# A change to a kernel

A Trainium2 kernel in Tile for eight cores. Each change is traced through the code before it is run; then its result is given, and at the end why.

## The inputs

From the reference program:

~~~python
D_MODEL = 1024
BATCH = 1
SEQ = 512
DEPTH = 1
GRID_W = 64
D_CONV = 512
CONV_K = 31
NA_HEADS = 8
NA_HEAD_DIM = 64
D_NA = NA_HEADS * NA_HEAD_DIM
D_IN = 2 * D_CONV + 3 * D_NA
D_MIX = D_CONV + D_NA
WIN_H = 8
WIN_W = 16
QB = WIN_W
KBW = 2 * WIN_W
N_COL_BLOCKS = GRID_W // QB
N_EXPERTS = 32
TOP_K = 4
D_FF = D_MODEL
SWIGLU_LIMIT = 7.0
SWIGLU_ALPHA = 1.702
MOE_BLOCK = 128
EPS = 1e-5
kernel_name = "hybrid_conformer_conv_natten2d_moe_encoder"
_drawn_inputs = setup_float32
def setup_float32(seed: int = 0) -> dict:
    key = jax.random.key(0)
    ks = jax.random.split(key, 22)
    def nrm(k, shape, scale):
        return jax.random.normal(k, shape, jnp.float32) * scale
    return {
        "x": nrm(ks[0], (BATCH, SEQ, D_MODEL), 1.0),
        "g_mix": 1.0 + nrm(ks[1], (DEPTH, D_MODEL), 0.02),
        "w_in": nrm(ks[2], (DEPTH, D_MODEL, D_IN), D_MODEL ** -0.5),
        "b_in": nrm(ks[3], (DEPTH, D_IN), 0.01),
        "conv_w": nrm(ks[4], (DEPTH, CONV_K, D_CONV), CONV_K ** -0.5),
        "conv_b": nrm(ks[5], (DEPTH, D_CONV), 0.01),
        "ln_g": 1.0 + nrm(ks[6], (DEPTH, D_CONV), 0.02),
        "ln_b": nrm(ks[7], (DEPTH, D_CONV), 0.01),
        "rpb": nrm(ks[8], (DEPTH, NA_HEADS, 2 * WIN_H - 1, 2 * WIN_W - 1), 0.02),
        "w_out": nrm(ks[9], (DEPTH, D_MIX, D_MODEL), D_MIX ** -0.5),
        "b_out": nrm(ks[10], (DEPTH, D_MODEL), 0.01),
        "g_ffn": 1.0 + nrm(ks[11], (DEPTH, D_MODEL), 0.02),
        "w_router": nrm(ks[12], (DEPTH, D_MODEL, N_EXPERTS), D_MODEL ** -0.5),
        "b_router": nrm(ks[13], (DEPTH, N_EXPERTS), 0.01),
        "w_gate": nrm(ks[14], (DEPTH, N_EXPERTS, D_MODEL, D_FF), D_MODEL ** -0.5),
        "b_gate": nrm(ks[15], (DEPTH, N_EXPERTS, D_FF), 0.01),
        "w_up": nrm(ks[16], (DEPTH, N_EXPERTS, D_MODEL, D_FF), D_MODEL ** -0.5),
        "b_up": nrm(ks[17], (DEPTH, N_EXPERTS, D_FF), 0.01),
        "w_down": nrm(ks[18], (DEPTH, N_EXPERTS, D_FF, D_MODEL), D_FF ** -0.5),
        "b_down": nrm(ks[19], (DEPTH, N_EXPERTS, D_MODEL), 0.01),
        "g_final": 1.0 + nrm(ks[20], (D_MODEL,), 0.02),
    }
def setup_float32(seed=0):
    import zlib
    import numpy as np
    out = dict(_drawn_inputs(seed))
    spreads = {}
    factors = {'ln_b': 4.794,
     'rpb': 4.608,
     'b_gate': 8.0,
     'b_up': 8.0,
     'b_down': 8.0,
     'g_final': 8.702,
     'b_in': 2.667}
    for name, (base, spread) in spreads.items():
        noise = np.random.default_rng([zlib.crc32(name.encode()), seed]).standard_normal(out[name].shape)
        drawn = base * np.exp(spread * noise) if base else spread * noise
        out[name] = __import__('jax').numpy.asarray(drawn.astype(out[name].dtype))
    for name, factor in factors.items():
        out[name] = (out[name] * factor).astype(out[name].dtype)
    return out
def setup_inputs():
    return {k: jnp.asarray(v).astype(jnp.bfloat16) for k, v in setup_float32(0).items()}
~~~

## The kernel

This version passes the check below. Parts that the changes do not touch are left out, as marked.

~~~python
import numpy as np
import ml_dtypes
import concourse.bass as bass
from concourse import mybir
F32 = mybir.dt.float32
BF = mybir.dt.bfloat16
I32 = mybir.dt.int32
ACT = mybir.ActivationFunctionType
ALU = mybir.AluOpType
AX = mybir.AxisListType
GROUPS = [list(range(8))]
CORES = ("core_a", "core_b", "hbm")
EPS = 1e-5
START = (0, 8, 24, 32)
def input_shard_spec():
    return {
        "conv_w": (None, None, CORES),
        "conv_b": (None, CORES),
        "rpb": (None, CORES, None, None),
        "w_gate": (None, CORES, None, None),
        "b_gate": (None, CORES, None),
        "w_up": (None, CORES, None, None),
        "b_up": (None, CORES, None),
        "w_down": (None, CORES, None, None),
    }
def _consts():
# ... lines 27 to 29 left out
    iota = np.tile(np.arange(128, dtype=np.float32) - 256, (128, 1))
# ... lines 31 to 38 left out
    b16 = np.tile(np.eye(16, dtype=np.float32), (8, 1))
    mk = masks.transpose(1, 0, 2).reshape(128, 96)
    return np.concatenate([idn, anti, tri, iota, mk, b16], 1).astype(ml_dtypes.bfloat16)
def kernel(tc, ins, outs):
# ... lines 43 to 48 left out
    with (
# ... lines 50 to 52 left out
        tc.tile_pool(name="dp", bufs=1, space=bass.MemoryType.DRAM) as dp,
    ):
        pp_cm = tc.psum_pool(name="pp", bufs=8)
        pp = pp_cm.__enter__()
        def ps(shape, dt=F32):
            return pp.tile(shape, dt, name="ps", tag="ps")
        c71 = cp.tile([1, 1], F32, name="c71")
        nc.vector.memset(c71[:], 71.0)
        nhalf = cp.tile([128, 4], F32, name="nhalf")
        nc.gpsimd.memset(nhalf[:], -0.5)
        def rsqrt_col(ap):
            nc.gpsimd.tensor_tensor(out=ap, in0=ap, in1=nhalf[0:ap.shape[0], 0:ap.shape[1]], op=ALU.pow)
        x_sb = wk.tile([128, 4, 1024], BF, name="x_sb", tag="b8", bufs=3)
        cst = cp.tile([128, 624], BF, name="cst")
# ... lines 67 to 71 left out
        ones_t = cp.tile([128, 128], BF, name="ones")
        ones = ones_t[:]
        id2_t = cp.tile([128, 64], BF, name="id2")
        id2 = id2_t[:]
        sel = cp.tile([128, 4, 64], BF, name="sel")
        junk = wk.tile([128, 1024], BF, name="junk")
# ... lines 78 to 85 left out
        w_in = wk.tile([128, 8, 5, 64], BF, name="w_in", tag="b5", bufs=2)
# ... lines 87 to 90 left out
        gmg = cp.tile([128, 8], BF, name="gmg")
        nc.scalar.dma_start(out=gmg[:], in_=ins["g_mix"].rearrange("o (p k) -> p (o k)", k=8))
        vr = cp.tile([16, 128], BF, name="vr")
# ... lines 94 to 97 left out
        cwr = cp.tile([32, 128], BF, name="cwr")
        rpad = dp.tile([16, padrow], BF, name="rpad")
        rsb = cp.tile([16, padrow], BF, name="rsb")
# ... lines 101 to 106 left out
        onef = cp.tile([128, 128], F32, name="onef")
        nc.gpsimd.memset(onef[:], 1.0)
        nc.gpsimd.memset(ones, 1.0)
        onb = cp.tile([128, 128], BF, name="onb")
        nc.gpsimd.memset(onb[:], 1.0 / 512)
        U = wk.tile([128, 544], BF, name="U", tag="b1", bufs=6)
        nc.gpsimd.memset(U[:], 0.0)
        toep = cp.tile([128, 8, padrow], BF, name="toep")
# ... lines 115 to 119 left out
        rows = cp.tile([33, 1024], BF, name="rows")
        bout = rows[0:1]
        w_rt = cp.tile([128, 8, 32], BF, name="w_rt")
        b_rt = cp.tile([64, 32], BF, name="b_rt")
        bgu = cp.tile([72, 128], BF, name="bgu")
        b_dn = cp.tile([48, 1024], BF, name="b_dn")
        nc.vector.memset(b_dn[:], 0.0)
        gfin = cp.tile([64, 1024], BF, name="gfin")
# ... lines 128 to 138 left out
        SYNC = mybir.DependencyInfo(mybir.DependencyClass.Sync, mybir.DependencyReason.DATA)
        NOSYNC = mybir.DependencyInfo(mybir.DependencyClass.NoSync, mybir.DependencyReason.DATA)
        pieces, stream = [], []
        def queue_half(nm, src_, hh, quarters=False):
            t = wp.tile([128, 8, 512], BF, name=nm, tag="w")
            if quarters:
                for c in range(2):
                    for q in range(2):
                        c0 = 512 * hh + 256 * c
                        pieces.append((t[:, 4 * q:4 * q + 4, 256 * c:256 * c + 256], src_[:, 4 * q:4 * q + 4, c0:c0 + 256]))
                return t
            for q in range(4):
                pieces.append((t[:, 2 * q:2 * q + 2, :], src_[:, 2 * q:2 * q + 2, 512 * hh:512 * hh + 512]))
            return t
        def pump(n, after=None):
            for o_, i_ in pieces[:n]:
                d = nc.sync.dma_start(out=o_, in_=i_)
                depth = 4 if len(stream) > 12 else 7
                if len(stream) >= depth:
                    tc.add_manual_dep(d.ins, stream[-depth].ins.name, SYNC, reason="bound the pieces in flight")
                if stream:
                    tc.add_manual_dep(d.ins, stream[-1].ins.name, NOSYNC, reason="pieces in order")
                if after is not None:
                    tc.add_manual_dep(d.ins, after.ins.name, SYNC, reason="leave the queues to the exchange")
# ... lines 163 to 171 left out
        for hh in range(2):
            t = wp.tile([128, 8, 512], BF, name="w_out", tag="w")
# ... lines 174 to 180 left out
        def queue_gu(e):
            wgu[e] = [[queue_half(f"w{i}", wv_[e][i], b) for i in range(2)] for b in range(2)]
        def queue_d(e):
            wdn[e] = [queue_half("wd", wv_[e][2], b) for b in range(2)]
# ... lines 185 to 193 left out
        warm = cp.tile([128, 256], BF, name="warm")
# ... lines 195 to 200 left out
        idf = cp.tile([128, 128], F32, name="idf")
# ... lines 202 to 204 left out
        gmf = cp.tile([128, 8], F32, name="gmf")
        nc.vector.tensor_copy(out=gmf[:], in_=gmg[:])
        ssq = cp.tile([128, 4], F32, name="ssq")
        rst = cp.tile([128, 4], F32, name="rst")
        junk2 = wk.tile([128, 1024], BF, name="junk2", tag="b2", bufs=8)
        xT = wk.tile([128, 8, 512], BF, name="xT", tag="b8", bufs=3)
        wh = wk.tile([128, 8, 5, 64], BF, name="wh", tag="b5", bufs=2)
        wl = wk.tile([128, 8, 128], BF, name="wl", tag="b2", bufs=8)
# ... lines 213 to 227 left out
        cwh = cp.tile([128, 32], F32, name="cwh")
# ... lines 229 to 232 left out
        dg = wk.tile([128, 16, 2, 64], BF, name="dg", tag="b4", bufs=3)
        for hh in range(2):
            t_ = nc.gpsimd.tensor_tensor(out=dg[:, 8 * hh:8 * hh + 8], in0=id2.unsqueeze(1).unsqueeze(1).broadcast_to([128, 8, 2, 64]),
                                    in1=cwh[:].rearrange("p (h j) -> p j h", h=2)[:, 8 * hh:8 * hh + 8].unsqueeze(3).broadcast_to([128, 8, 2, 64]), op=ALU.mult)
            tc.add_manual_dep(t_.ins, rs_done.ins.name, SYNC, reason="token scales first")
# ... lines 238 to 242 left out
        rsh = cp.tile([128, 2, 4], BF, name="rsh")
        rsh32 = cp.tile([128, 2, 4], F32, name="rsh32")
# ... lines 245 to 247 left out
        diag = wk.tile([128, 2, 4, 128], BF, name="diag", tag="b2", bufs=8)
# ... lines 249 to 262 left out
        rsb_ = wk.tile([128, 512], F32, name="rs_b", tag="b2", bufs=8)
        nc.scalar.copy(rsb_[:], prs[:])
        nc.tensor.transpose(pcol[:, 0:16], vr[:], cst[0:16, 0:16])
        colv = cp.tile([128, 16], F32, name="colv")
        t_ = nc.vector.tensor_copy(out=colv[:], in_=pcol[:, 0:16])
        tc.add_manual_dep(t_.ins, wl_done.ins.name, SYNC, reason="weights first")
# ... lines 269 to 275 left out
        ag = wk.tile([128, 512], F32, name="ag", tag="b2", bufs=8)
        nc.vector.tensor_tensor(out=ag[:], in0=pag[:], in1=rsb_[:], op=ALU.mult)
        th = wk.tile([64, 512], F32, name="th", tag="b2", bufs=8)
        nc.scalar.activation(out=th[:], in_=ag[64:128], func=ACT.Tanh, bias=colv[64:128, 9:10], scale=0.5)
        a_sb = wk.tile([64, 512], F32, name="a_sb", tag="b2", bufs=8)
# ... lines 281 to 283 left out
        qk = wk.tile([128, 512], F32, name="qk", tag="b2", bufs=8)
        nc.vector.tensor_tensor(out=qk[:], in0=pqk[:], in1=rsb_[:], op=ALU.mult)
        nc.vector.tensor_tensor(out=U[64:128, 15:527], in0=th[:], in1=U[0:64, 15:527], op=ALU.subtract)
        qT = wk.tile([64, 512], BF, name="qT", tag="b1", bufs=6)
        kT = wk.tile([64, 512], BF, name="kT", tag="b1", bufs=6)
        nc.scalar.activation(out=qT[:].rearrange("p (n i q) -> p n i q", n=4, q=16), in_=qk[0:64, :].rearrange("p (i n q) -> p n i q", n=4, q=16), func=ACT.Identity, bias=colv[0:64, 10:11], scale=0.125)
        nc.vector.tensor_scalar(out=kT[:], in0=qk[64:128, :], scalar1=colv[64:128, 11:12], scalar2=None, op0=ALU.add)
        v32 = wk.tile([64, 512], F32, name="v32", tag="b2", bufs=8)
        nc.vector.tensor_tensor(out=v32[:], in0=pvt[:], in1=rsb_[0:64], op=ALU.mult)
        vT = wk.tile([64, 4, 8, 32], BF, name="vT", tag="b2", bufs=8)
# ... lines 294 to 299 left out
        bias = cp.tile([128, 3, 8, 32], BF, name="bias")
# ... lines 301 to 303 left out
        yx = wk.tile([128, 4, 4, 256], BF, name="yx", tag="b8", bufs=3)
        yz = nc.gpsimd.memset(yx[:], 0.0)
        tc.add_manual_dep(yz.ins, bias_done.ins.name, SYNC, reason="not needed early")
        sz = nc.gpsimd.memset(sel[:], 0.0)
        tc.add_manual_dep(sz.ins, yz.ins.name, NOSYNC, reason="not needed early")
        for n in range(4):
            nc.gpsimd.tensor_copy(out=sel[:, n, 16 * n:16 * n + 16], in_=cst[:, 608:624])
        ms = wk.tile([128, 4, 64], BF, name="ms")
        negm = cp.tile([128, 4], F32, name="negm")
        rsum = cp.tile([128, 4], F32, name="rsum")
        rinv = cp.tile([128, 4], F32, name="rinv")
        kv = kT[:].rearrange("p (i c) -> p i c", c=64)
        p_sb = wk.tile([128, 4, 256], BF, name="p_sb", tag="b2", bufs=8)
        pT_sb = wk.tile([128, 4, 2, 128], BF, name="pT_sb", tag="b2", bufs=8)
        v_sb = wk.tile([128, 8, 64], BF, name="v_sb", tag="b1", bufs=6)
        vTf = vT[:].rearrange("p n r c -> p (n r c)")
        pcv, pcx = ps([128, 512]), ps([128, 16])
        def conv_taps(lo, hi):
            for j in range(lo, hi):
                w_ = dg[:, j].rearrange("p h c -> p (h c)")
                nc.tensor.matmul(pcv[:], lhsT=w_, rhs=U[:, j:j + 512], start=j == 0, stop=j == 15)
                nc.tensor.matmul(pcx[:], lhsT=w_, rhs=U[:, j + 512:j + 528], start=j == 0, stop=j == 15)
        def scores(n):
            psc = ps([128, 8, 32])
            nc.tensor.matmul(psc[:], lhsT=anti, rhs=bias[:, (0, 1, 1, 2)[n]], start=True, stop=False)
            nc.tensor.matmul(psc[:], lhsT=qT[:, 128 * n:128 * n + 128], rhs=kv[:, :, START[n]:START[n] + 32], start=False, stop=True)
            nc.vector.tensor_reduce(out=negm[:, n:n + 1], in_=psc[:], axis=AX.XY, op=ALU.max, negate=True)
            nc.scalar.activation(out=p_sb[:, n, :], in_=psc[:].rearrange("p a b -> p (a b)"), func=ACT.Exp, bias=negm[:, n:n + 1], accum_out=rsum[:, n:n + 1])
            nc.vector.reciprocal(out=rinv[:, n:n + 1], in_=rsum[:, n:n + 1])
        def ptrans(n):
            pt = ps([128, 2, 128], BF)
            for hh in range(2):
                nc.tensor.transpose(pt[:, hh, :], p_sb[:, n, 128 * hh:128 * hh + 128], idn)
            nc.vector.tensor_copy(out=pT_sb[:, n], in_=pt[:])
# ... lines 338 to 355 left out
        clo = wk.tile([64, 512], F32, name="clo", tag="b2", bufs=8)
        nc.scalar.copy(clo[:, 0:496], pcv[64:128, 16:512])
        nc.vector.tensor_copy(out=clo[:, 496:512], in_=pcx[64:128, :])
        cT = wk.tile([64, 512], F32, name="cT", tag="b2", bufs=8)
# ... lines 360 to 362 left out
        bgf = cp.tile([128, 4, 8], F32, name="bgf")
        nc.vector.tensor_copy(out=bgf[:].rearrange("p e k -> p (e k)"), in_=pbg[:, 0:32])
        buf1 = cp.tile([128, 4, 8], F32, name="buf1")
        nc.vector.tensor_scalar(out=buf1[:].rearrange("p e k -> p (e k)"), in0=pbg[:, 32:64], scalar1=1.0, scalar2=None, op0=ALU.add)
        gff = cp.tile([128, 8], F32, name="gff")
        nc.vector.tensor_copy(out=gff[:], in_=pbg[:, 64:72])
        wrg = wk.tile([128, 8, 32], F32, name="wrg", tag="b1", bufs=6)
        wrh = wk.tile([128, 2, 8, 32], BF, name="wrh", tag="b1", bufs=6)
# ... lines 371 to 373 left out
        cr = wk.tile([128, 4, 64], F32, name="cr", tag="b1", bufs=6)
        mr = wk.tile([16, 8, 4, 64], BF, name="mr", tag="b4", bufs=3)
# ... lines 376 to 381 left out
        def fillers(n, after):
            for _ in range(n):
                m = nc.tensor.matmul(pw2[:], lhsT=warm[:, 0:128], rhs=warm[:], start=True, stop=True)
                tc.add_manual_dep(m.ins, after.ins.name, NOSYNC, reason="in the pause")
        with tc.collective(replica_groups=GROUPS, shared_outs=[cr[:], mr[:]], sems=2) as cc:
# ... lines 387 to 394 left out
            mA = wk.tile([128, 4, 64], BF, name="mA")
            fillers(5, m)
            cc.wait_inc(cc.sems[0], inc_a, acquire=[cr[:]])
            def attn_part(hh, after):
                for r in range(4):
                    m = nc.tensor.matmul(ph[hh][:], lhsT=mA[:, r, :], rhs=w_out[hh][:, 4 + r, :], start=False, stop=False)
                    if r == 0:
                        tc.add_manual_dep(m.ins, after.ins.name, NOSYNC, reason="statistics first")
            crb = wk.tile([128, 4, 64], BF, name="crb", tag="b1", bufs=6)
            t_ = nc.vector.tensor_copy(out=crb[:], in_=cr[:])
            t2_ = nc.vector.tensor_copy(out=mA[0:64], in_=pmv[:, 0::2, :])
            tc.add_manual_dep(t2_.ins, t_.ins.name, NOSYNC, reason="statistics first")
            nc.scalar.copy(mA[64:128], pmv[:, 1::2, :])
            pmu = ps([128, 64])
            for r in range(4):
                m = nc.tensor.matmul(pmu[:], lhsT=onb[:], rhs=crb[:, r, :], start=r == 0, stop=r == 3)
            attn_part(0, m)
            pump(4)
            pump(16, after=ct_done)
            dlt = wk.tile([128, 4, 64], F32, name="dlt", tag="b1", bufs=6)
            nc.vector.tensor_tensor(out=dlt[:], in0=cr[:], in1=pmu[:].unsqueeze(1).broadcast_to([128, 4, 64]), op=ALU.subtract)
            sq = cp.tile([128, 4, 64], BF, name="sq")
            nc.scalar.activation(out=sq[:], in_=dlt[:], func=ACT.Square)
            pvar = ps([64, 1])
            for r in range(4):
                m = nc.tensor.matmul(pvar[:], lhsT=sq[:, r, :], rhs=onb[:, 0:1], start=r == 0, stop=r == 3)
            attn_part(1, m)
            rv = cp.tile([64, 1], F32, name="rv")
            nc.vector.tensor_scalar(out=rv[:], in0=pvar[:], scalar1=EPS, scalar2=None, op0=ALU.add)
            rsqrt_col(rv[:])
            rdg = cp.tile([64, 64], F32, name="rdg")
            nc.vector.tensor_scalar(out=rdg[:], in0=idf[0:64, 0:64], scalar1=rv[:], scalar2=None, op0=ALU.mult)
            ry = ps([128, 64])
            m = nc.tensor.matmul(ry[:], lhsT=onef[0:64, :], rhs=rdg[:], start=True, stop=True)
            fillers(11, m)
            nc.vector.tensor_tensor(out=dlt[:], in0=dlt[:], in1=ry[:].unsqueeze(1).broadcast_to([128, 4, 64]), op=ALU.mult)
            thz = wk.tile([128, 4, 64], F32, name="thz", tag="b1", bufs=6)
            zz = wk.tile([128, 4, 64], F32, name="zz", tag="b1", bufs=6)
            mT = wk.tile([128, 2, 4, 64], BF, name="mT", tag="b1", bufs=6)
            for r0 in (0, 2):
                for r in (r0, r0 + 1):
                    nc.scalar.activation(out=thz[:, r], in_=dlt[:, r], func=ACT.Tanh, scale=colv[:, r:r + 1], bias=colv[:, 4 + r:5 + r])
                    nc.vector.tensor_scalar(out=zz[:, r], in0=dlt[:, r], scalar1=colv[:, r:r + 1], scalar2=colv[:, 4 + r:5 + r], op0=ALU.mult, op1=ALU.add)
                rr = slice(r0, r0 + 2)
                nc.vector.scalar_tensor_tensor(out=thz[:, rr], in0=thz[:, rr], scalar=1.0, in1=zz[:, rr], op0=ALU.add, op1=ALU.mult)
                nc.vector.tensor_copy(out=mT[:, 0, rr], in_=thz[:, rr])
            nc.vector.tensor_tensor(out=mT[:, 1], in0=thz[:], in1=mT[:, 0], op=ALU.subtract)
            def out_proj(hh, s_, rs):
                for r in rs:
                    nc.tensor.matmul(ph[hh][:], lhsT=mT[:, s_, r, :], rhs=w_out[hh][:, r, :], start=False, stop=s_ == 1 and r == 3)
            out_proj(0, 0, (0, 1))
            out_proj(1, 0, (0, 1))
            for hh in range(2):
                out_proj(hh, 0, (2, 3))
                out_proj(hh, 1, range(4))
        h_sb = wk.tile([64, 1024], F32, name="h_sb", tag="b4", bufs=3)
        hss = cp.tile([64, 2], F32, name="hss")
        hb = cp.tile([64, 1024], BF, name="hb")
        nc.vector.tensor_copy(out=h_sb[:, 0:512], in_=ph[0][:])
        nc.scalar.copy(h_sb[:, 512:1024], ph[1][:])
        xall = wk.tile([128, 4, 1024], BF, name="xall", tag="b8", bufs=3)
        ga = cp.tile([6, 4, 8, 16], F32, name="ga")
        gT = cp.tile([48, 64], F32, name="gT")
        with tc.collective(replica_groups=GROUPS, shared_outs=[xall[:], ga[:]], sems=2) as cc:
            px = [ps([128, 4, 64]), ps([128, 4, 64])]
            xr = wk.tile([128, 2, 8, 64], BF, name="xr", tag="b2", bufs=8)
            plg = ps([64, 32])
            pw2 = ps([128, 256])
            def logits(a_, b_, ks, start=False, stop=False):
                for k in ks:
                    nc.tensor.matmul(plg[:], lhsT=xr[:, a_, k, :], rhs=wrh[:, b_, k, :], start=start and k == ks[0], stop=stop and k == ks[-1])
            for hh in range(2):
                sl = slice(512 * hh, 512 * hh + 512)
                ks = range(4 * hh, 4 * hh + 4)
                for k in ks:
                    m = nc.tensor.transpose(px[hh][:, k - 4 * hh, :], h_sb[:, 128 * k:128 * k + 128], idf[0:64, 0:64])
                if hh == 0:
                    fillers(5, m)
                nc.vector.scalar_tensor_tensor(out=junk[0:64, sl], in0=h_sb[:, sl], scalar=1.0 / 1024, in1=h_sb[:, sl], op0=ALU.mult, op1=ALU.mult, accum_out=hss[:, hh:hh + 1])
                nc.scalar.copy(xr[:, 0, ks[0]:ks[-1] + 1], px[hh][:])
                nc.vector.tensor_tensor(out=xr[:, 1, ks[0]:ks[-1] + 1], in0=px[hh][:], in1=xr[:, 0, ks[0]:ks[-1] + 1], op=ALU.subtract)
                hb_done = nc.scalar.copy(hb[:, sl], h_sb[:, sl])
                logits(0, 0, ks, start=hh == 0)
                logits(0, 1, ks)
                logits(1, 0, ks, stop=hh == 1)
            inc_a = cc.remote_dma_broadcast_einops(xall[:], hb[:], remote_sem=cc.sems[0], repeat="R (n q) c -> S (R q) n c", sizes={"q": 16})
            pump(1, after=hb_done)
            for hh in range(2):
                pgf = ps([64, 512])
                nc.tensor.matmul(pgf[:], lhsT=ones[32:33, 0:64], rhs=rows[32:33, 512 * hh:512 * hh + 512], start=True, stop=True)
                nc.scalar.copy(gfin[:, 512 * hh:512 * hh + 512], pgf[:])
            for _ in range(12):
                nc.tensor.matmul(pw2[:], lhsT=warm[:, 0:128], rhs=warm[:], start=True, stop=True)
            hr = cp.tile([64, 1], F32, name="hr")
            nc.vector.scalar_tensor_tensor(out=hr[:], in0=hss[:, 0:1], scalar=EPS, in1=hss[:, 1:2], op0=ALU.add, op1=ALU.add)
            rsqrt_col(hr[:])
            lg = cp.tile([64, 32], F32, name="lg")
            nc.vector.scalar_tensor_tensor(out=lg[:], in0=plg[:], scalar=hr[:], in1=b_rt[:], op0=ALU.mult, op1=ALU.add)
            t8 = cp.tile([64, 8], F32, name="t8")
            nc.vector.max(out=t8[:], in_=lg[:])
            nm = cp.tile([64, 1], F32, name="nm")
            nc.vector.tensor_scalar(out=nm[:], in0=t8[:, 0:1], scalar1=-1.0, scalar2=None, op0=ALU.mult)
            ex = cp.tile([64, 32], F32, name="ex")
            nc.scalar.activation(out=ex[:], in_=lg[:], func=ACT.Exp, bias=nm[:])
            gs = cp.tile([64, 1], F32, name="gs")
            gt = cp.tile([64, 8, 6], F32, name="gt")
            gtv = gt[:, :, 0:4]
            nc.gpsimd.tensor_copy(out=gt[:, :, 4], in_=hr[:].broadcast_to([64, 8]))
            nc.vector.scalar_tensor_tensor(out=gtv, in0=lg[:].rearrange("p (s e) -> p s e", e=4), scalar=t8[:, 3:4],
                                           in1=ex[:].rearrange("p (s e) -> p s e", e=4), op0=ALU.is_ge, op1=ALU.mult, accum_out=gs[:])
            gt_done = nc.vector.tensor_copy(out=gt[:, :, 5], in_=gs[:].broadcast_to([64, 8]))
            pgt = ps([48, 64])
            m = nc.tensor.transpose(pgt[:], gt[:].rearrange("p s e -> p (s e)"), idf[0:64, 0:64])
            fillers(4, m)
            nc.vector.tensor_copy(out=gT[:], in_=pgt[:])
            inc_b = cc.remote_dma_broadcast_einops(ga[:], gT[:], remote_sem=cc.sems[1], rearrange="R (S e) (n q) -> S e n R q", sizes={"q": 16})
            gn = cp.tile([64, 48], F32, name="gn")
            nc.vector.reciprocal(out=gs[:], in_=gs[:])
            nc.vector.tensor_scalar(out=gn[:], in0=gt[:].rearrange("p s e -> p (s e)"), scalar1=gs[:], scalar2=None, op0=ALU.mult)
            pgt2 = ps([48, 64])
            m = nc.tensor.transpose(pgt2[:], gn[:], idf[0:64, 0:64])
            fillers(3, m)
            gTb = cp.tile([48, 64], BF, name="gTb")
            nc.scalar.copy(gTb[:], pgt2[:])
            pp_cm.__exit__(None, None, None)
            p2_cm = tc.psum_pool(name="p2", bufs=1)
            p2 = p2_cm.__enter__()
            B = [p2.tile([128, 512], F32, name=f"B{i}", tag=f"B{i}") for i in range(8)]
            nc.vector.memset(B[0][:], 0.0)
            nc.vector.memset(B[1][:], 0.0)
            hbias = wk.tile([64, 1024], F32, name="hbias", tag="b4", bufs=3)
            for hh in range(2):
                sl = slice(512 * hh, 512 * hh + 512)
                nc.tensor.matmul(B[6 + hh][0:64, :], lhsT=gTb[:], rhs=b_dn[:, sl], start=True, stop=True)
                nc.scalar.copy(hbias[:, sl], B[6 + hh][0:64, :])
            for i in range(2):
                nc.tensor.matmul(B[2][:, 256 * i:256 * i + 256], lhsT=warm[:, 0:128], rhs=warm[:], start=True, stop=True)
            cc.wait_inc(cc.sems[1], inc_b, acquire=[ga[:]])
            cc.wait_inc(cc.sems[0], inc_a, acquire=[xall[:]])
        pgn = B[0][:, 0:24].rearrange("p (n e) -> p n e", e=6)
        for n in range(4):
            last = nc.tensor.transpose(pgn[:, n, :], ga[:, n].rearrange("e r q -> e (r q)"), idf[0:6, 0:6])
        for i in range(2):
            d = nc.tensor.matmul(B[3][:, 256 * i:256 * i + 256], lhsT=warm[:, 0:128], rhs=warm[:], start=True, stop=True)
            tc.add_manual_dep(d.ins, last.ins.name, NOSYNC, reason="in the pause")
        nreg = [nc.tensor.shape_register(e) for e in range(4)]
        nxreg = nc.tensor.shape_register(4)
        nc.tensor.move_shape([nxreg], [[(1, 1)]])
        mk = cp.tile([128, 4, 4], BF, name="mk")
        nc.vector.tensor_scalar(out=mk[:], in0=pgn[:, :, 0:4], scalar1=0.0, scalar2=None, op0=ALU.is_gt)
        rs16 = cp.tile([128, 4], BF, name="rs16")
        nc.vector.tensor_copy(out=rs16[:], in_=pgn[:, :, 4])
        rsf = cp.tile([128, 4], F32, name="rsf")
        nc.vector.tensor_copy(out=rsf[:], in_=rs16[:])
        pct = B[2][0:1, 0:4]
        for n in range(4):
            nc.tensor.matmul(pct, lhsT=ones[:, 0:1], rhs=mk[:, n, :], start=n == 0, stop=n == 3)
        ppos = B[1][:, 0:16].rearrange("p (n e) -> p n e", e=4)
        for n in range(4):
            for m in range(n):
                nc.tensor.matmul(ppos[:, n, :], lhsT=ones, rhs=mk[:, m, :], start=m == 0, stop=False)
            last = nc.tensor.matmul(ppos[:, n, :], lhsT=tri, rhs=mk[:, n, :], start=n == 0, stop=True)
        for i in range(6, 6 + 10):
            d = nc.tensor.matmul(B[min(i, 15) // 2][:, 256 * (i % 2):256 * (i % 2) + 256], lhsT=warm[:, 0:128], rhs=warm[:], start=True, stop=True)
            tc.add_manual_dep(d.ins, last.ins.name, SYNC, reason="after the slots")
        cnt = cp.tile([1, 4], mybir.dt.uint8, name="cnt")
        nc.vector.tensor_scalar(out=cnt[:], in0=pct, scalar1=1.0, scalar2=128.0, op0=ALU.max, op1=ALU.min)
        ovt = cp.tile([1, 1], F32, name="ovt")
        nc.vector.tensor_reduce(out=ovt[:], in_=pct, axis=AX.X, op=ALU.max)
        nov = cp.tile([1, 2], I32, name="nov")
        nc.vector.tensor_scalar(out=nov[:, 0:1], in0=ovt[:], scalar1=1.0, scalar2=127.0, op0=ALU.max, op1=ALU.add)
        nc.vector.tensor_scalar(out=nov[:, 1:2], in0=nov[:, 0:1], scalar1=7, scalar2=None, op0=ALU.arith_shift_right)
        nfill = cp.tile([1, 1], I32, name="nfill")
        nsum = cp.tile([1, 1], F32, name="nsum")
        nc.scalar.activation(out=junk[0:1, 0:4], in_=pct, func=ACT.Copy, scale=-0.25, accum_out=nsum[:])
        nc.scalar.activation(out=nsum[:], in_=nsum[:], func=ACT.Tanh, bias=c71[0:1, :])
        nc.scalar.activation(out=nfill[:], in_=nsum[:], func=ACT.Copy, bias=128.0, scale=127.0)
        pos = cp.tile([128, 4, 4], F32, name="pos")
        nc.vector.scalar_tensor_tensor(out=pos[:], in0=mk[:], scalar=-256.0, in1=ppos, op0=ALU.mult, op1=ALU.add)
        P = wk.tile([128, 4, 4, 128], BF, name="P", tag="b5", bufs=2)
        def one_hot(eng, n):
            for e in range(4):
                r_ = eng.tensor_scalar(out=P[:, n, e, :], in0=iota, scalar1=pos[:, n, e:e + 1], scalar2=rsf[:, n:n + 1], op0=ALU.is_equal, op1=ALU.mult)
            return r_
        gtok = cp.tile([128, 4, 6], F32, name="gtok")
        nc.vector.tensor_copy(out=gtok[:], in_=pgn)
        def gates_over_rs2():
            ri2 = cp.tile([128, 4], F32, name="ri2")
            nc.vector.scalar_tensor_tensor(out=ri2[:], in0=rsf[:], scalar=2.0, in1=rsf[:], op0=ALU.mult, op1=ALU.mult)
            nc.vector.tensor_tensor(out=ri2[:], in0=ri2[:], in1=gtok[:, :, 5], op=ALU.mult)
            nc.vector.reciprocal(out=ri2[:], in_=ri2[:])
            gtokb = cp.tile([128, 4, 4], BF, name="gtokb")
            nc.vector.tensor_tensor(out=gtokb[:], in0=gtok[:, :, 0:4], in1=ri2[:].unsqueeze(2).broadcast_to([128, 4, 4]), op=ALU.mult)
            return gtokb
        packed = nc.tensor.value_load(cnt[:].bitcast(I32))
        vals = [(packed >> (8 * e)) & 255 for e in range(4)]
        nc.tensor.move_shape(nreg, [[(1, v)] for v in vals])
        nblk = nc.values_load(nov[0:1, 1:2], min_val=1, max_val=4)
        def overflow_block(e, posr, gtokb):
            pe_ = cp.tile([128, 4], F32, name="pe_")
            ge_ = cp.tile([128, 4], BF, name="ge_")
            bg_ = cp.tile([128, 8], F32, name="bg_")
            bu_ = cp.tile([128, 8], F32, name="bu_")
            one = bass.ds(e, 1)
            nc.vector.tensor_copy(out=pe_[:].unsqueeze(2), in_=posr[:, :, one])
            nc.vector.tensor_copy(out=ge_[:].unsqueeze(2), in_=gtokb[:, :, one])
            nc.vector.tensor_copy(out=bg_[:].unsqueeze(1), in_=bgf[:, one, :])
            nc.vector.tensor_copy(out=bu_[:].unsqueeze(1), in_=buf1[:, one, :])
            wq_ = [ins[nm][0, one].rearrange("o (k p) f -> p (o k) f", p=128) for nm in ("w_gate", "w_up", "w_down")]
            P2 = wk.tile([128, 4, 128], BF, name="P2", tag="b1", bufs=6)
            for n in range(4):
                nc.vector.tensor_scalar(out=P2[:, n, :], in0=iota, scalar1=pe_[:, n:n + 1], scalar2=rsf[:, n:n + 1], op0=ALU.is_equal, op1=ALU.mult)
            xg2 = wk.tile([128, 8, 128], BF, name="xg2", tag="b2", bufs=8)
            with tc.For_i(0, 8, 1) as k_:
                pk = B[3][:, 0:128]
                xk = wk.tile([128, 4, 128], BF, name="xk", tag="b2", bufs=8)
                gk = cp.tile([128, 1], F32, name="gk")
                nc.vector.tensor_copy(out=xk[:], in_=xall[:, :, bass.ds(k_ * 128, 128)])
                nc.vector.tensor_copy(out=gk[:], in_=gff[:, bass.ds(k_, 1)])
                for n in range(4):
                    nc.tensor.matmul(pk, lhsT=xk[:, n, :], rhs=P2[:, n, :], start=n == 0, stop=n == 3)
                nc.vector.tensor_scalar(out=xg2[:, bass.ds(k_, 1), :], in0=pk.unsqueeze(1), scalar1=gk[:], scalar2=None, op0=ALU.mult)
            pg2 = B[4][:, 0:1]
            for n in range(4):
                nc.tensor.matmul(pg2, lhsT=P2[:, n, :], rhs=ge_[:, n:n + 1], start=n == 0, stop=n == 3)
            gs2 = cp.tile([128, 1], F32, name="gs2")
            nc.vector.tensor_copy(out=gs2[:], in_=pg2)
            PT2 = wk.tile([128, 4, 128], BF, name="PT2", tag="b1", bufs=6)
            pt = B[5][:, 0:256].bitcast(BF).rearrange("p (n s) -> p n s", n=4)
            for n in range(4):
                nc.tensor.transpose(pt[:, n, :], P2[:, n, :], idn)
            nc.vector.tensor_copy(out=PT2[:], in_=pt)
            def cols(i, c):
                w_ = wk.tile([128, 8, 128], BF, name="w2", tag="b2", bufs=8)
                nc.gpsimd.dma_start(out=w_[:], in_=wq_[i][:, :, bass.ds(c * 128, 128)])
                return w_
            hT2 = wk.tile([128, 8, 128], BF, name="hT2", tag="b2", bufs=8)
            with tc.For_i(0, 8, 1) as f_:
                p2_ = [B[3][:, 0:128], B[4][:, 0:128]]
                for i in range(2):
                    w_ = cols(i, f_)
                    for k in range(8):
                        nc.tensor.matmul(p2_[i], lhsT=w_[:, k, :], rhs=xg2[:, k, :], start=k == 0, stop=k == 7)
                g2 = wk.tile([128, 3, 128], F32, name="g2", tag="b2", bufs=8)
                bb_ = cp.tile([128, 2], F32, name="bb_")
                nc.vector.tensor_copy(out=bb_[:, 0:1], in_=bg_[:, bass.ds(f_, 1)])
                nc.vector.tensor_copy(out=bb_[:, 1:2], in_=bu_[:, bass.ds(f_, 1)])
                nc.vector.tensor_scalar(out=g2[:, 0], in0=p2_[0], scalar1=bb_[:, 0:1], scalar2=7.0, op0=ALU.add, op1=ALU.min)
                nc.scalar.activation(out=g2[:, 1], in_=g2[:, 0], func=ACT.Tanh, scale=0.851)
                nc.vector.tensor_scalar(out=g2[:, 2], in0=p2_[1], scalar1=bb_[:, 1:2], scalar2=-6.0, op0=ALU.add, op1=ALU.max)
                nc.vector.tensor_scalar(out=g2[:, 2], in0=g2[:, 2], scalar1=8.0, scalar2=None, op0=ALU.min)
                nc.vector.scalar_tensor_tensor(out=g2[:, 0], in0=g2[:, 1], scalar=1.0, in1=g2[:, 0], op0=ALU.add, op1=ALU.mult)
                nc.vector.tensor_tensor(out=hT2[:, bass.ds(f_, 1), :], in0=g2[:, 0:1], in1=g2[:, 2:3], op=ALU.mult)
            y2 = wk.tile([128, 1024], BF, name="y2", tag="b2", bufs=8)
            with tc.For_i(0, 8, 1) as c_:
                w_ = cols(2, c_)
                py = B[3][:, 0:128]
                for f in range(8):
                    nc.tensor.matmul(py, lhsT=hT2[:, f, :], rhs=w_[:, f, :], start=f == 0, stop=f == 7)
                nc.vector.tensor_scalar(out=y2[:, bass.ds(c_ * 128, 128)], in0=py, scalar1=gs2[:], scalar2=None, op0=ALU.mult)
            for n in range(4):
                for hh in range(2):
                    sl = slice(512 * hh, 512 * hh + 512)
                    py = B[4 + hh][:]
                    nc.tensor.matmul(py, lhsT=PT2[:, n, :], rhs=y2[:, sl], start=True, stop=True)
                    yq = yx[:, 2 * hh:2 * hh + 2, n, :]
                    nc.vector.tensor_tensor(out=yq, in0=py.rearrange("p (q c) -> p q c", q=2), in1=yq, op=ALU.add)
        with tc.If(nblk > 1, preferred_fallthrough_block=False):
            posr = cp.tile([128, 4, 4], F32, name="posr")
            nc.vector.scalar_tensor_tensor(out=posr[:], in0=mk[:], scalar=-2000.0, in1=pos[:], op0=ALU.mult, op1=ALU.add)
            nc.vector.tensor_scalar(out=posr[:], in0=posr[:], scalar1=2000.0, scalar2=None, op0=ALU.add)
            gtb_ = gates_over_rs2()
            nc.tensor.move_shape([nxreg], [[(1, 512)]])
            with tc.For_i(1, nblk, 1):
                nc.vector.tensor_scalar(out=posr[:], in0=posr[:], scalar1=-128.0, scalar2=None, op0=ALU.add)
                with tc.For_i(0, 4, 1) as e_:
                    overflow_block(e_, posr, gtb_)
        pump(1000, after=gt_done)
        p3 = one_hot(nc.gpsimd, 3)
        for n in range(3):
            one_hot(nc.vector, n)
        xg = wk.tile([128, 8, 512], BF, name="xg", tag="b8", bufs=3)
        def gather(k, n):
            for e in range(4):
                nc.tensor.matmul(B[k][:, 128 * e:128 * e + 128].shape_from_register(nreg[e]), lhsT=xall[:, n, 128 * k:128 * k + 128],
                                 rhs=P[:, n, e, :].shape_from_register(nreg[e]), start=n == 0 and e == 0, stop=n == 2 and e == 3)
        for k in range(8):
            gather(k, 0)
        nfreg = nc.tensor.shape_register(5)
        nc.tensor.move_shape([nfreg], [[(1, nc.tensor.value_load(nfill[0:1, 0:1]))]])
        for k in range(8):
            for n in (1, 3, 2):
                gather(k, n)
            if k % 2:
                nc.vector.tensor_scalar(out=xg[:, k, :], in0=B[k][:], scalar1=gff[:, k:k + 1], scalar2=None, op0=ALU.mult)
            else:
                nc.scalar.activation(out=xg[:, k, :], in_=B[k][:], func=ACT.Copy, scale=gff[:, k:k + 1])
        gtokb = gates_over_rs2()
        y_sb = wk.tile([128, 4, 1024], BF, name="y_sb", tag="b8", bufs=3)
        hT = [wk.tile([128, 8, 128], BF, name=f"hT{i}", tag="b2", bufs=8) for i in range(2)]
        gsl = cp.tile([128, 4], F32, name="gsl")
        PT = wk.tile([128, 4, 4, 128], BF, name="PT", tag="b5", bufs=2)
        hst = wk.tile([128, 1024], BF, name="hst", tag="b2", bufs=8)
        r_ = nc.gpsimd.tensor_tensor(out=h_sb[:], in0=h_sb[:], in1=hbias[:], op=ALU.add)
        tc.add_manual_dep(r_.ins, p3.ins.name, SYNC, reason="one-hot blocks first")
        nc.gpsimd.tensor_copy(out=hst[0:64], in_=h_sb[:])
        nc.gpsimd.tensor_tensor(out=hst[64:128], in0=h_sb[:], in1=hst[0:64], op=ALU.subtract)
        for e1 in range(4):
            pt = B[4 + e1][:, 0:256].bitcast(BF).rearrange("p (n s) -> p n s", n=4)
            for n in range(4):
                nc.tensor.transpose(pt[:, n, :], P[:, n, e1, :], idn)
            if e1 == 3:
                nc.vector.tensor_copy(out=PT[:, e1], in_=pt)
            else:
                nc.scalar.copy(PT[:, e1], pt)
        late = []
        def gate_up(e, b, between=None):
            hte = hT[e % 2]
            pg_ = [B[2 * b * (e < 3) + i][:].rearrange("p (f s) -> p f s", f=4) for i in range(2)]
            for pt_, w_ in zip(pg_, wgu[e][b]):
                for k in range(8):
                    for f in range(4):
                        nc.tensor.matmul(pt_[:, f, :].shape_from_register(nreg[e]), lhsT=w_[:, k, 128 * f:128 * f + 128],
                                         rhs=xg[:, k, 128 * e:128 * e + 128].shape_from_register(nreg[e]), start=k == 0 and f == 0, stop=k == 7 and f == 3)
                if between:
                    between()
                    between = None
            g1 = wk.tile([128, 4, 128], BF, name="g1", tag="b1", bufs=6)
            u1 = wk.tile([128, 4, 128], BF, name="u1", tag="b1", bufs=6)
            t1 = wk.tile([128, 4, 128], BF, name="t1", tag="b2", bufs=8)
            for f in range(4):
                fi = 4 * b + f
                st = nc.vector.tensor_scalar(out=g1[:, f, :], in0=pg_[0][:, f, :], scalar1=bgf[:, e, fi:fi + 1], scalar2=7.0, op0=ALU.add, op1=ALU.min)
            nc.scalar.activation(out=t1[:], in_=g1[:], func=ACT.Tanh, scale=0.851)
            for f in range(4):
                fi = 4 * b + f
                nc.scalar.activation(out=u1[:, f, :], in_=pg_[1][:, f, :], func=ACT.Identity, bias=buf1[:, e, fi:fi + 1])
            while late:
                f_ = late.pop(0)()
                if e < 4:
                    tc.add_manual_dep(f_.ins, st.ins.name, SYNC, reason="next half first")
            def finish():
                r_ = nc.vector.tensor_scalar(out=u1[:], in0=u1[:], scalar1=-6.0, scalar2=8.0, op0=ALU.max, op1=ALU.min)
                nc.vector.tensor_tensor(out=u1[:], in0=g1[:], in1=u1[:], op=ALU.mult)
                nc.vector.scalar_tensor_tensor(out=hte[:, 4 * b:4 * b + 4, :], in0=t1[:], scalar=1.0, in1=u1[:], op0=ALU.add, op1=ALU.mult)
                return r_
            late.append(finish)
        def down(e, hh):
            while late:
                late.pop(0)()
            py = B[4 + hh * (e < 2)][:].rearrange("p (c s) -> p c s", c=4)
            for f in range(8):
                for c in range(4):
                    nc.tensor.matmul(py[:, c, :].shape_from_register(nreg[e]), lhsT=wdn[e][hh][:, f, 128 * c:128 * c + 128],
                                     rhs=hT[e % 2][:, f, :].shape_from_register(nreg[e]), start=f == 0 and c == 0, stop=f == 7 and c == 3)
                if e == 2 and hh == 0 and f % 2:
                    fill()
            yT = wk.tile([128, 4, 128], BF, name="yT", tag="b1", bufs=6)
            if hh:
                nc.vector.tensor_copy(out=yT[:], in_=py)
            else:
                nc.scalar.copy(yT[:], py)
            return yT
        def to_slots(e, hh, yT):
            pt = (B[6 + hh][:, 0:256] if e < 2 else B[5][:, 256 * hh:256 * hh + 256]).bitcast(BF)
            for c in range(4):
                nc.tensor.transpose(pt[:, 128 * c:128 * c + 128], yT[:, c, :], idn)
            return scale_y(e, hh, pt)
        def scale_y(e, hh, src):
            sl = slice(512 * hh, 512 * hh + 512)
            if e == 2 and hh:
                for i in range(2):
                    nc.vector.tensor_scalar(out=y_sb[:, e, Q[2 + i]], in0=src[:, 256 * i:256 * i + 256], scalar1=gsl[:, e:e + 1], scalar2=None, op0=ALU.mult)
            elif hh != (e == 1):
                return nc.vector.tensor_scalar(out=y_sb[:, e, sl], in0=src, scalar1=gsl[:, e:e + 1], scalar2=None, op0=ALU.mult)
            else:
                return nc.scalar.activation(out=y_sb[:, e, sl], in_=src, func=ACT.Copy, scale=gsl[:, e:e + 1])
        def fill():
            for _ in range(2):
                nc.tensor.matmul(B[5][:, 256:512].shape_from_register(nfreg), lhsT=warm[:, 0:128], rhs=warm[:].shape_from_register(nfreg), start=True, stop=True)
        gate_up(0, 0)
        gate_up(0, 1)
        for e in range(4):
            for n in range(4):
                nc.tensor.matmul(B[4][:, e:e + 1], lhsT=P[:, n, e, :], rhs=gtokb[:, n, e:e + 1], start=n == 0, stop=n == 3)
        nc.vector.tensor_copy(out=gsl[:], in_=B[4][:, 0:4])
        gate_up(1, 0)
        gate_up(1, 1)
        yT = [down(0, 0), down(0, 1)]
        gate_up(2, 0)
        gate_up(2, 1)
        to_slots(0, 0, yT[0])
        to_slots(0, 1, yT[1])
        yT = [down(1, 0), down(1, 1)]
        def slots_1():
            to_slots(1, 0, yT[0])
            to_slots(1, 1, yT[1])
        gate_up(3, 0, slots_1)
        ysend = wp.tile([128, 4, 1024], BF, name="ysend", tag="w")
        yr = wp.tile([128, 4, 1024], BF, name="yr", tag="w")
        oall = wp.tile([128, 4, 1024], BF, name="oall", tag="w")
        hs = wp.tile([64, 1024], BF, name="hs", tag="w")
        osc = wp.tile([128, 4, 1024], BF, name="osc", tag="w")
        fall = cp.tile([128, 4, 1], F32, name="fall")
        fss = cp.tile([64, 4], F32, name="fss")
        fs = cp.tile([64, 1], F32, name="fs")
        fr = cp.tile([64, 1], F32, name="fr")
        ov = out.rearrange("o (p n) d -> (o p) n d", n=4)
        L, R_ = slice(0, 512), slice(512, 1024)
        Q = [slice(256 * q, 256 * q + 256) for q in range(4)]
        QB = (2, 6, 0, 2)
        def scatter(q, es, b0=None, last=3, first=0):
            b0 = QB[q] if b0 is None else b0
            for e in es:
                for n in range(4):
                    d = B[b0 + n // 2][:, 256 * (n % 2):256 * (n % 2) + 256]
                    m = nc.tensor.matmul(d, lhsT=PT[:, e, n, :], rhs=y_sb[:, e, Q[q]], start=e == first and n % 2 == 0 and n <= 2 * (e == 0), stop=e == last and n % 2 == 1)
                    if e == 0 and n % 2:
                        nc.tensor.matmul(B[b0 + n // 2][:].shape_from_register(nxreg), lhsT=idn,
                                         rhs=yx[:, q, n - 1:n + 1, :].rearrange("p n c -> p (n c)").shape_from_register(nxreg), start=False, stop=False)
            return m
        part = wk.tile([128, 4, 256], BF, name="part", tag="b2", bufs=8)
        def park():
            scatter(3, (0, 1), 4, 1)
            nc.scalar.copy(part[:, 0:2], B[4][:].rearrange("p (n c) -> p n c", n=2))
            nc.vector.tensor_copy(out=part[:, 2:4], in_=B[5][:].rearrange("p (n c) -> p n c", n=2))
        def unpark():
            nc.tensor.matmul(B[QB[3] + 1][:], lhsT=idn, rhs=part[:, 2:4, :].rearrange("p n c -> p (n c)"), start=True, stop=False)
        def quarter_down(q):
            py = B[4][:, 256 * (q % 2):256 * (q % 2) + 256].rearrange("p (c s) -> p c s", c=2)
            for f in range(8):
                for c in range(2):
                    c0 = 256 * (q % 2) + 128 * c
                    nc.tensor.matmul(py[:, c, :].shape_from_register(nreg[3]), lhsT=wdn[3][q // 2][:, f, c0:c0 + 128],
                                     rhs=hT[1][:, f, :].shape_from_register(nreg[3]), start=f == 0 and c == 0, stop=f == 7 and c == 1)
            yT = wk.tile([128, 2, 128], BF, name="yT", tag="b1", bufs=6)
            nc.scalar.copy(yT[:], py)
            return yT
        def quarter_slots(q, yT):
            pt = B[5][:, 128 * q:128 * q + 128].bitcast(BF)
            for c in range(2):
                nc.tensor.transpose(pt[:, 128 * c:128 * c + 128], yT[:, c, :], idn)
            nc.vector.tensor_scalar(out=y_sb[:, 3, Q[q]], in0=pt, scalar1=gsl[:, 3:4], scalar2=None, op0=ALU.mult)
        def evac(q):
            nc.vector.tensor_copy(out=ysend[:, 0:2, Q[q]], in_=B[QB[q]][:].rearrange("p (n c) -> p n c", n=2))
            nc.scalar.copy(ysend[:, 2:4, Q[q]], B[QB[q] + 1][:].rearrange("p (n c) -> p n c", n=2))
        def residual(pf, sl):
            m = nc.tensor.matmul(pf, lhsT=id2, rhs=hst[:, sl], start=True, stop=False)
            tc.add_manual_dep(m.ins, last_s.ins.name, NOSYNC, reason="the last quarter first")
        with tc.collective(replica_groups=GROUPS, shared_outs=[yr[:], oall[:], fall[:]], shared_ins=[ysend[:], hs[:], fr[:]], sems=8) as cc:
            pf = [B[i][0:64, 0:256] for i in (6, 5, 7, 4)]
            def send(k, sl):
                return cc.remote_dma_broadcast_einops(yr[:, :, sl], ysend[:, :, sl], remote_sem=cc.sems[k],
                                                      rearrange="R (S q) n c -> S (R q) n c", sizes={"q": 16})
# ... lines 849 to 856 left out
            tc.add_manual_dep(t_.ins, tanh_.ins.name, NOSYNC, reason="the table of the root after the last tanh")
# ... lines 858 to 886 left out
            def gather(q):
                for n in range(4):
                    nc.tensor.matmul(pf[q], lhsT=sel[:, n, :], rhs=yr[:, n, Q[q]], start=False, stop=n == 3)
                nc.scalar.activation(out=junk[0:64, Q[q]], in_=pf[q], func=ACT.Square, scale=1.0 / 32, accum_out=fss[:, q:q + 1])
                if q == 3:
                    nc.scalar.activation(out=fr[:], in_=fss[:, 3:4], func=ACT.Sqrt, bias=fs[:])
                    r_ = nc.vector.reciprocal(out=fr[:], in_=fr[:])
                h_ = nc.vector.tensor_tensor(out=hs[:, Q[q]], in0=pf[q], in1=gfin[:, Q[q]], op=ALU.mult)
                if q == 3:
                    tc.add_manual_dep(h_.ins, r_.ins.name, NOSYNC, reason="the token scales first")
                if q == 1:
                    nc.vector.scalar_tensor_tensor(out=fs[:], in0=fss[:, 0:1], scalar=EPS, in1=fss[:, 1:2], op0=ALU.add, op1=ALU.add)
                elif q == 2:
                    nc.vector.tensor_tensor(out=fs[:], in0=fs[:], in1=fss[:, 2:3], op=ALU.add)
            def publish(k, dst, src):
                return cc.remote_dma_broadcast_einops(dst, src, remote_sem=cc.sems[k], repeat="R (q n) c -> S (R q) n c", sizes={"q": 16})
            cc.wait_inc(cc.sems[0], incs[0], acquire=[yr[:, :, L]])
            gather(0)
            i0 = publish(3, oall[:, :, Q[0]], hs[:, Q[0]])
            gather(1)
            i1 = publish(7, oall[:, :, Q[1]], hs[:, Q[1]])
            for q in (2, 3):
                residual(pf[q], Q[q])
            for q in (2, 3):
                cc.wait_inc(cc.sems[q - 1], incs[q - 1], acquire=[yr[:, :, Q[q]]])
                gather(q)
            ifr = publish(6, fall[:], fr[:])
            ib, ic = (publish(4 + i, oall[:, :, Q[2 + i]], hs[:, Q[2 + i]]) for i in range(2))
# ... lines 915 to 919 left out
            def scaled(eng, n, sl):
                if eng is nc.scalar:
                    eng.activation(out=osc[:, n, sl], in_=oall[:, n, sl], func=ACT.Copy, scale=fall[:, n, :])
                else:
                    eng.tensor_scalar(out=osc[:, n, sl], in0=oall[:, n, sl], scalar1=fall[:, n, :], scalar2=None, op0=ALU.mult)
# ... lines 925 to 935 left out
~~~

## The check

Each version is built for the chip and then run in the instruction-level simulator with its race detector on. The run must end, and the outputs must be finite and agree with the reference within bounds. A version can fail by a data race, a semaphore race, a deadlock, NaN or inf, wrong values, a read of memory that it has not written, or a refusal by the build. The simulator fills memory that was never written with NaN and refuses most reads of bytes that still belong to an earlier tile. Tile gives a tile its slot at its first write; tiles of one tag take their slots in the order in which the code first writes them, while other ready work may be reordered; a deadlock over slots is found when the kernel is built.

## Change 1, to the kernel above

~~~diff
--- before.py
+++ after.py
@@ -534,7 +534,7 @@
         pgn = B[0][:, 0:24].rearrange("p (n e) -> p n e", e=6)
         for n in range(4):
             last = nc.tensor.transpose(pgn[:, n, :], ga[:, n].rearrange("e r q -> e (r q)"), idf[0:6, 0:6])
-        for i in range(2):
+        for i in range(1):
             d = nc.tensor.matmul(B[3][:, 256 * i:256 * i + 256], lhsT=warm[:, 0:128], rhs=warm[:], start=True, stop=True)
             tc.add_manual_dep(d.ins, last.ins.name, NOSYNC, reason="in the pause")
         nreg = [nc.tensor.shape_register(e) for e in range(4)]
@@ -554,7 +554,7 @@
             for m in range(n):
                 nc.tensor.matmul(ppos[:, n, :], lhsT=ones, rhs=mk[:, m, :], start=m == 0, stop=False)
             last = nc.tensor.matmul(ppos[:, n, :], lhsT=tri, rhs=mk[:, n, :], start=n == 0, stop=True)
-        for i in range(6, 6 + 10):
+        for i in range(6, 6 + 8):
             d = nc.tensor.matmul(B[min(i, 15) // 2][:, 256 * (i % 2):256 * (i % 2) + 256], lhsT=warm[:, 0:128], rhs=warm[:], start=True, stop=True)
             tc.add_manual_dep(d.ins, last.ins.name, SYNC, reason="after the slots")
         cnt = cp.tile([1, 4], mybir.dt.uint8, name="cnt")
~~~

### Trace

1. The diff has two hunks, both in the router section after the second collective.
 - Hunk 1: the filler loop after the `pgn` transposes goes from `range(2)` to `range(1)`. It writes `B[3][:, 256*i:256*i+256]`, so only columns 0:256 remain.
 - Hunk 2: the filler loop after the slot counts goes from `range(6, 16)` to `range(6, 14)`. It writes `B[min(i, 15) // 2]`, half `i % 2`. No semaphore, tag or SBUF buffer changes.

2. Hunk 1 by hand: i = 0 writes B[3] columns 0:256 on 128 partitions, and i = 1 used to write 256:512. Does any reader of B[3] columns 256:512 lose its data? In hunk 2's loop, i = 6 gives bank 6 // 2 = 3, half 0, and i = 7 gives bank 3, half 1. Both still run. No printed line between the loops reads B[3]; `pgn` is in B[0], `pct` in B[2], `ppos` in B[1]. B[3] is filled in full either way, so this hunk closes.

3. Hunk 2 by hand. Old trips: 6, 7 fill B[3]; 8, 9 fill B[4]; 10, 11 fill B[5]; 12, 13 fill B[6]; 14, 15 fill B[7]. New trips end at i = 13, the second half of B[6]. No trip reaches B[7]. Each removed matmul had `lhsT=warm[:, 0:128]` and 256 moving columns, so the pair wrote all 128 partitions and 512 fp32 columns of that bank.

4. Who else writes B[7] before its first full read? The tiles come from the new pool `p2`, with tag `B7`. The zero memsets name `B[0]` and `B[1]` only. The `hbias` loop writes `B[6 + hh][0:64, :]`; with hh = 1 that is B[7] partitions 0 to 63, all columns. The two fillers before `wait_inc` write B[2]. `overflow_block` uses B[3], B[4] and B[5] only. So before `gather`, partitions 64 to 127 of B[7] have no writer under this tile.

5. Does `gather(7, n)` cover them? Its output is `B[k][:, 128 * e:128 * e + 128].shape_from_register(nreg[e])`, with `nreg[e]` loaded from `cnt`, clamped to 1..128. For a count of 64, expert 0 writes columns 0:64 on 128 partitions, and 64:128 stay as they were; expert 1 starts again at 128. The order of n (0, then 1, 3, 2) only repeats the same columns.

6. Can all counts be 128? There are 512 tokens, each with 4 chosen experts, so about 2048 routed pairs spread over 32 experts: 64 each on average. Filling 128 for all 32 experts would need 4096. Some core therefore has an expert below 128; a gap in columns is certain on at least one core.

7. Does `start=True` on the first matmul fill the gap? The Trainium skill's PSUM page says that such a matmul clears the written-bits of the bank over the written quadrants, while bytes that it does not write keep their old data. No zero is stored in partitions 64 to 127, columns count to 128. The gap survives the whole accumulation.

8. Is the gap read? After gather(7, 1), (7, 3), (7, 2), k = 7 is odd, so the line is `nc.vector.tensor_scalar(out=xg[:, k, :], in0=B[k][:], ...)`. It reads all 512 columns on all 128 partitions, with no register shape. On a short expert it meets bytes that this tile never wrote: either never-written memory or leftovers of a tile of the closed `pp` pool. Both are refused by the check.

9. Remaining banks at the same read: B[0] and B[1] have memsets; B[2] has both halves from its fillers; B[3] to B[6] have the new loop's trips 6 to 13. Only B[7] is bare. Later, `gate_up` limits its moving operand to `nreg[e]` columns of `xg`, so the stale columns would not reach results; that spares the values, not the read itself.

10. Ordering: the removed matmuls carried only dependencies of their own on `last`, and no other instruction waits on them, so no wait is lost for another consumer. No new race, slot cycle or semaphore change follows from either hunk.

11. Weighing: the first hunk is harmless, as trip 7 covers it. The second takes away the only full-height write of B[7] before the full-bank read at k = 7, and does so on every schedule because no later write comes between. The forecast is a failure by a read of unwritten or earlier-tile PSUM bytes, ahead of any value error.

Verdict before the run: it reads memory that it has not written, or goes out of bounds (chance of passing: 3 in 100).

### Result

The version read memory that it had not written, or went out of bounds.

~~~text
concourse.bass_interp.WorkerFailure: Worker process crashed during simulation: 1 (exit code 1), 2 (exit code 1), 3 (exit code 1), 4 (exit code 1), 5 (exit code 1), 6 (exit code 1), 7 (exit code 1), 8 (exit code 1)
Worker 1 raised RuntimeError: Attempt to read data for psum tensor B7_870 (id: 46) accessed memory that's potentially conflicting with
- ps_307 (line 58, id: 3)
- ps_522 (line 58, id: 18)
~~~

## Trying a fix

Steps 3, 4 and 8 already found this: B7_870 is B[7], and ps_307 and ps_522 are tiles of the closed pp pool, made at line 58. `range(6, 6 + 8)` set it off. A repair must write B[7] completely; a memset spares the shortened loops.

~~~diff
--- before.py
+++ after.py
@@ -523,4 +523,5 @@
             nc.vector.memset(B[0][:], 0.0)
             nc.vector.memset(B[1][:], 0.0)
+            nc.vector.memset(B[7][:], 0.0)
             hbias = wk.tile([64, 1024], F32, name="hbias", tag="b4", bufs=3)
             for hh in range(2):
~~~

The memset stores zeros over all 128 partitions and 512 columns of B[7] before the bias matmul and `gather(7, 0)`, just as B[0] and B[1] already get them, so the full-bank read finds bytes of its own tile. B[3] to B[6] keep both halves from trips 6 to 13. The new first write waits only for earlier pp tiles, whose uses all come before it, and needs no extra space; a slot cycle or second bare bank is unlikely. Chance of passing: 95 in 100.

The patched version passed the check.

The run confirms that zeros in B[7] satisfy the full-bank read and that no other bank is bare; it was not run on a chip. The patch keeps both trims, and it only quiets the check: by the printed code no result uses the bytes that it fills. It adds a Vector memset that the B[7] bias matmul must follow. "A repair must write B[7] completely" is false: the bias matmul already covers partitions 0 to 63, so a memset of 64 to 127 would fill the gap.

## Why change 1 failed

The rule is the checker's: most reads of bytes still held by an earlier tile are refused, the evacuation at k = 7 among them. The Trainium skill's PSUM page adds that `first_mm` clears bits and not data, so `start` fills no gap. Before the change, trips 14 and 15 protected the read.

By the printed code no result needs the bytes: `gate_up` streams `xg` through `shape_from_register(nreg[e])`. On a chip this is not run.

The trace in hindsight. The forecast was right, by the right cause. Steps 3 to 5 decided it, with step 8 for the full-bank read.

Step 11 is false in two phrases. "the only full-height write of B[7]": the `gather` matmuls also write 128 partitions, as step 5 says; the removed pair was the only write to cover all 512 columns at that height. "no later write comes between": 16 `gather` matmuls into B[7] do (4 values of n times 4 experts); they leave the columns beyond `nreg[e]`.

Step 10 is false in two phrases as well. "carried only dependencies of their own on `last`": trips 14 and 15 overwrote partitions 0 to 63 of B[7], so they also had to follow the copy of `B[6 + hh][0:64, :]` into `hbias`. "no other instruction waits on them": the evacuation at k = 7 reads bytes that only they wrote, so it depended on them. No ordering is lost all the same, because the `gather` matmuls into B[7] follow that copy and the evacuation follows them; what is lost is the write, which the memset in the patched version supplies.

The message settles step 8's "either never-written memory or leftovers": leftovers of `ps` tiles. Eight workers crashed, while step 6 had proved one core; the reason is printed for worker 1 alone.

To carry over. When filler matmuls are trimmed, list for each PSUM bank which columns and partitions every remaining write covers before the first full-bank read. Matmuls shaped by a register cover only the count, and `start` fills nothing.
